# A change to a kernel

A Trainium2 kernel in raw Bass. Each change is traced through the code before it is run; then its result is given, and at the end why.

## The inputs

From the reference program:

~~~python
D_MODEL = 1024
BATCH = 1
SEQ = 2048
DEPTH = 1
MEM_LEN = 256
GLA_HEADS = 4
GLA_DK = D_MODEL // 16
GLA_DV = D_MODEL // 8
GLA_KW = GLA_HEADS * GLA_DK
GLA_WIDTH = GLA_HEADS * GLA_DV
GLA_GATE_RANK = 16
GLA_TAU = 16.0
GLA_CHUNK = 64
CONV_CH = D_MODEL // 4
CONV_WIDTH = 3
XA_HEADS = 4
XA_DH = D_MODEL // 16
XA_WIDTH = XA_HEADS * XA_DH
MIX_WIDTH = GLA_WIDTH + CONV_CH + XA_WIDTH
IN_SIZES = (GLA_KW, GLA_KW, GLA_WIDTH, GLA_WIDTH, GLA_GATE_RANK,
            CONV_CH, CONV_CH, CONV_CH, XA_WIDTH)
IN_COLS = sum(IN_SIZES)
D_FF = 4 * D_MODEL
LN_EPS = 1e-5
RMS_EPS = 1e-6
kernel_name = "hybrid_gla_shortconv_memxattn_deepnorm"
_drawn_inputs = setup_inputs
def setup_inputs(seed: int = 0) -> dict:
    key = jax.random.key(seed)
    ks = jax.random.split(key, 20)
    f32 = jnp.float32
    beta = (8.0 * DEPTH) ** -0.25
    def nrm(k, shape, scale):
        return jax.random.normal(k, shape, f32) * scale
    L = DEPTH
    return {
        "x": jax.random.normal(ks[0], (BATCH, SEQ, D_MODEL), f32),
        "mem": jax.random.normal(ks[1], (BATCH, MEM_LEN, D_MODEL), f32),
        "w_in": nrm(ks[2], (L, D_MODEL, IN_COLS), D_MODEL ** -0.5),
        "w_gate_up": nrm(ks[3], (L, GLA_GATE_RANK, GLA_KW), GLA_GATE_RANK ** -0.5),
        "b_gate": nrm(ks[4], (L, GLA_KW), 0.1),
        "conv_w": nrm(ks[5], (L, CONV_WIDTH, CONV_CH), CONV_WIDTH ** -0.5),
        "gla_norm_g": 1.0 + nrm(ks[6], (L, GLA_DV), 0.02),
        "w_mem_kv": nrm(ks[7], (L, D_MODEL, 2 * XA_WIDTH), D_MODEL ** -0.5),
        "w_out": nrm(ks[8], (L, MIX_WIDTH, D_MODEL), beta * MIX_WIDTH ** -0.5),
        "ln1_g": 1.0 + nrm(ks[9], (L, D_MODEL), 0.02),
        "ln1_b": nrm(ks[10], (L, D_MODEL), 0.02),
        "w_ff1": nrm(ks[11], (L, D_MODEL, D_FF), D_MODEL ** -0.5),
        "w_ff2": nrm(ks[12], (L, D_FF, D_MODEL), beta * D_FF ** -0.5),
        "ln2_g": 1.0 + nrm(ks[13], (L, D_MODEL), 0.02),
        "ln2_b": nrm(ks[14], (L, D_MODEL), 0.02),
    }
def setup_inputs(seed=0):
    import zlib
    import numpy as np
    out = dict(_drawn_inputs(seed))
    spreads = {}
    factors = {'b_gate': 6.1,
     'gla_norm_g': 22.899,
     'ln1_g': 2.734,
     'ln1_b': 2.766,
     'ln2_g': 7.522,
     'ln2_b': 7.883,
     'mem': 3.957,
     'w_mem_kv': 3.886}
    for name, (base, spread) in spreads.items():
        noise = np.random.default_rng([zlib.crc32(name.encode()), seed]).standard_normal(out[name].shape)
        drawn = base * np.exp(spread * noise) if base else spread * noise
        out[name] = __import__('jax').numpy.asarray(drawn.astype(out[name].dtype))
    for name, factor in factors.items():
        out[name] = (out[name] * factor).astype(out[name].dtype)
    return out
~~~

## The kernel

This version passes the check below. Parts that the changes do not touch are left out, as marked.

~~~python
from contextlib import ExitStack
import concourse.bass as bass
from concourse import mybir
F32 = mybir.dt.float32
F32R = mybir.dt.float32r
U8 = mybir.dt.uint8
ALU = mybir.AluOpType
ACT = mybir.ActivationFunctionType
AX_X = mybir.AxisListType.X
P = 128
BLK = 512
CH = 128
NCH = BLK // CH
LEVELS = [1, 2, 4, 8, 16, 32, 64]
DK, DV, HEADS = 64, 128, 4
RANK = 16
LN_EPS, RMS_EPS = 1e-5, 1e-6
ALPHA = 2.0 ** 0.25
TAU = 16.0
RAW = 2
RING = 4
J_OUT_A, J_XQ, J_Q, J_OUT_B, J_K, J_C0, J_H0, J_V = 0, 4, 6, 8, 12, 14, 15, 16
J_B0, J_G0, J_G1, J_C1, J_H1, J_B1, J_G2, J_G3 = range(20, 28)
GATE_TILE = [J_G0, J_G1, J_G2, J_G3]
SC_XT, SC_XA, SC_GLA, SC_USES = 0, 4, 12, 20
# ... lines 26 to 32 stand in the diff
Y_TILE = [6, 7, 4, 0, 1, 5, 2, 3]
class Shared:
    pass
def three_products(pe):
    def three(dst, a_hi, a_lo, b_hi, b_lo, first, last, onto=False):
        pe.matmul(dst, a_hi, b_lo, start=first, stop=False, skip_group_check=onto)
        pe.matmul(dst, a_lo, b_hi, start=False, stop=False, skip_group_check=onto)
        return pe.matmul(dst, a_hi, b_hi, start=False, stop=last, skip_group_check=onto)
    return three
def hybrid_layer(nc, x, mem, w_in, w_gate_up, b_gate, conv_w, gla_norm_g, w_mem_kv, w_out,
                 ln1_g, ln1_b, w_ff1, w_ff2, ln2_g, ln2_b, normed, out):
    S, D = x.shape[1], x.shape[2]
    KT = D // P
    NBLK = S // BLK
# ... lines 47 to 61 left out
    SLOT_COL = {J_Q: 0, J_Q + 1: 128, J_K: 256, J_K + 1: 384, J_XQ: COL_XQ, J_XQ + 1: COL_XQ + 128,
# ... lines 63 to 72 left out
    with ExitStack() as ctx:
        def sb(name, shape, dt=F32):
            return ctx.enter_context(nc.sbuf_tensor(name, shape, dt))
        def sem(name):
            return ctx.enter_context(nc.semaphore(name))
# ... lines 78 to 80 left out
        ident = sb("ident", [P, P])
# ... lines 82 to 93 left out
        with ExitStack() as expand:
            def expand_sb(name, shape, dt=F32):
                return expand.enter_context(nc.sbuf_tensor(name, shape, dt))
# ... lines 97 to 109 left out
            with ExitStack() as early:
                early.enter_context(nc.sbuf_tensor("x_lo_first", [P, 3, 7, 512], F32R))
# ... lines 112 to 116 left out
        with ExitStack() as contract:
            def contract_sb(name, shape, dt=F32):
                return contract.enter_context(nc.sbuf_tensor(name, shape, dt))
# ... lines 120 to 126 left out
        y_hi = sb("y_hi", [P, KT, BLK], F32R)
        y_lo = sb("y_lo", [P, KT, BLK], F32R)
        xT_hi = sb("xT_hi", [P, KT, BLK], F32R)
        xT_lo = sb("xT_lo", [P, KT, BLK], F32R)
        qT = sb("qT", [P, 2, BLK])
        kT = sb("kT", [P, 2, BLK])
        v_rows = sb("v_rows", [P, NCH, HEADS * DV])
        xqT = sb("xqT", [P, 2, BLK])
        u = sb("u", [P, 2, BLK + 2])
        gate = sb("gate", [P, 2, BLK])
        k_dec = sb("k_dec", [P, BLK])
        b_last = sb("b_last", [P, 2, NCH])
# ... lines 139 to 145 stand in the diff
        rr = sb("rr", [P, 2, BLK])
        gin = sb("gin", [P, 2, BLK])
        y_raw = sb("y_raw", [P, 2, BLK])
        xy_raw = sb("xy_raw", [P, 2, BLK])
        xp = sb("xp", [P, 4, M])
        xpT = sb("xpT", [P, 2, 4 * P])
        k_dec_rows = xp[:, 0:2, :].rearrange("p a (b n) -> p (a b) n", n=P)
        probs = xpT[:, 0, 0:2 * CH]
        mkT = sb("mkT", [P, 2, M])
        mv = sb("mv", [P, 2, 256])
        masks = sb("masks", [P, 6, 2 * 64], U8)
# ... lines 157 to 163 left out
        head_sum = few[:, 24:26]
# ... lines 165 to 171 left out
        sc_banks = ctx.enter_context(nc.psum_tensor("sc", [P, 2, 512], F32))
        sc = [sc_banks[:, i, :] for i in range(2)]
        ob = ctx.enter_context(nc.psum_tensor("ob", [P, 512], F32))
# ... lines 175 to 178 left out
        main_free = [sem(f"main_free{i}") for i in range(RING)]
        sc_done = [sem(f"sc_done{i}") for i in range(2)]
        sc_free = [sem(f"sc_free{i}") for i in range(2)]
        ob_done, ob_free = sem("ob_done"), sem("ob_free")
        aux_done, aux_free = sem("aux_done"), sem("aux_free")
        x_landed = [sem(f"x_landed{i}") for i in range(4)]
        res_landed = [sem(f"res_landed{i}") for i in range(4)]
        stored = [sem(f"stored{i}") for i in range(4)]
        mem_landed = [sem(f"mem_landed{i}") for i in range(2)]
        small_landed, const_done, const_step = sem("small_landed"), sem("const_done"), sem("const_step")
        xt_hi_done = sem("xt_hi_done")
        low_hi_done, low_split = sem("low_hi_done"), sem("low_split")
# ... lines 191 to 197 stand in the diff
        act_step, dve_step, xy_copied = sem("act_step"), sem("dve_step"), sem("xy_copied")
        ff.banks, ff.main_banks, ff.sc_banks = [sc[0], sc[1], ob, aux], main_banks, sc_banks
        ff.main, ff.xg_banks = main, [[sc[0], sc[1]], [ob, aux]]
        ff.col_landed = sem("col_landed")
        ff.x_piece_landed = [sem(f"x_piece_landed{i}") for i in range(2)]
        ff.xg_done, ff.x_evac, ff.x_sum = sem("xg_done"), sem("x_evac"), sem("x_sum")
        ff.x_hi_done, ff.x_lo_done = sem("x_hi_done"), sem("x_lo_done")
        ff.w1_landed = [sem(f"w1_landed{i}") for i in range(4)]
        ff.w_sum, ff.slot_used = sem("w_sum"), sem("slot_used")
        ff.sem, ff.raw, ff.w_hi, ff.w_lo, ff.ident, ff.eps_ln = sem, raw, w_hi, w_lo, ident, eps_ln
        ff.hi_done, ff.lo_done, ff.row_used = hi_done, lo_done, row_used
        ff.main_free, ff.main_done, ff.stored = main_free, main_done, stored
        ff.first_slot = 28 * NBLK + 4
        ff.h_dram = nc.dram_tensor("h_dram", (2, 7, 16, P, 512), F32, kind="Internal").ap()
        ff.t_dram = nc.dram_tensor("t_dram", (4, 16, P, 512), F32, kind="Internal").ap()
        ff.xop_dram = nc.dram_tensor("xop_dram", (P, 4, 7, 512), F32, kind="Internal").ap()
        block = ctx.enter_context(nc.Block())
        def mixer_blocks_over(eng):
            eng.wait_ge(lo_done, 28 * NBLK)
            eng.wait_ge(yhi_ready, 8 * NBLK)
            eng.wait_ge(y_ready, 8 * NBLK)
            eng.wait_ge(main_done, 28 * NBLK - 4)
            eng.wait_ge(aux_done, AUX_USES * NBLK)
        def slot_n(t, j):
            if isinstance(t, int) and t == 0 and j < 8:
                return j
            return 28 * t - 4 + j
        def turn(t, j):
            if isinstance(t, int) and t == 0 and j < 8:
                return j // 4
            return 7 * t - 1 + j // 4
        def raw_turn(t, j):
            if isinstance(t, int) and t == 0 and j < 8:
# ... lines 231 to 236 left out
        def level_view(tile, s):
            return tile.rearrange("p (n w) -> p n w", w=2 * s)
        class Steps:
            def __init__(self, eng, semaphore, base):
                self.eng, self.semaphore, self.base, self.count = eng, semaphore, base, 0
            def mark(self, ins):
                ins.then_inc(self.semaphore, 1)
                self.count += 1
            def settle(self):
                self.eng.wait_ge(self.semaphore, self.base + self.count)
        @block.sync
        def _(sp):
            def load(t, j, source):
# ... lines 250 to 252 left out
                dst = raw[:, j % RAW, :].rearrange("p (k n) -> p k n", k=shape[1])
                sp.dma_start(dst, source).then_inc(raw_landed[j % RAW], 16)
            for i in range(4):
                src = wkv_v[:, :, P * i:P * i + P] if i < 2 else wkv_v[:, 4 * (i - 2):4 * (i - 2) + 4, 256:512]
# ... lines 257 to 276 left out
        def _(pool):
            pool.memset(ident[:, :], 0.0).then_inc(const_step, 1)
            pool.dma_start(rows[:, 2, :], mem[0, 0:P, :]).then_inc(mem_landed[0], 16)
            pool.wait_ge(const_step, 1)
            pool.affine_select(out=ident[:, :], in_=ident[:, :], compare_op=ALU.not_equal, fill=1.0, base=0,
                               pattern=[[-1, P]], channel_multiplier=1).then_inc(const_done, 1)
# ... lines 283 to 287 left out
            pool.memset(eps_ln[:, :], LN_EPS).then_inc(const_done, 1)
            for dst, src in ((low_raw, win_v[:, :, COL_LOW:COL_LOW + RANK]),
# ... lines 290 to 293 left out
                with nc.allow_non_contiguous_dma(reason="a few short rows, once"):
                    pool.dma_start(dst, src).then_inc(small_landed, 16)
# ... lines 296 to 299 left out
            for dst, src in ((ff.g1_col, ln1_g), (ff.b1_col, ln1_b)):
                with nc.allow_non_contiguous_dma(reason="one value a partition, once"):
                    pool.dma_start(dst[:, :], src[0].rearrange("(k p) -> p k", p=P)).then_inc(ff.col_landed, 16)
            pool.memset(mask_f, 1.0).then_inc(const_step, 1)
            for m in range(2):
                pool.wait_ge(sc_done[0], m + 1)
                pool.wait_ge(sc_done[1], m + 1)
                pool.dma_start(rows[:, 2 + m, :], x_rows[P * (2 + m):P * (3 + m), :]).then_inc(x_landed[2 + m], 16)
            pool.wait_ge(const_step, 2)
            for l, s in enumerate(LEVELS[:6]):
# ... lines 310 to 313 left out
            for l, s in enumerate(LEVELS[:6]):
# ... lines 315 to 318 left out
            pool.tensor_copy(masks[:, :, 0:64], mask_f)
            pool.tensor_copy(masks[:, :, 64:128], mask_f).then_inc(const_done, 1)
            def load_rows(t, j, landed):
                pool.nop(nofuse=True)
                pool.dma_start(rows[:, j, :], x_rows[bass.ds(BLK * t + P * j, P), :]).then_inc(landed[j], 16)
            def transposed(t, j):
                pool.wait_ge(sc_done[0], SC_USES * t + 2 + SC_XT + j + 1)
                pool.wait_ge(sc_done[1], SC_USES * t + 2 + SC_XT + j + 1)
            def store_normed(t, j):
# ... lines 328 to 350 stand in the diff
                pool.nop(nofuse=True)
                pool.tensor_tensor(y_lo[:, Y_TILE[i], :], src, y_hi[:, Y_TILE[i], :].bitcast(F32), ALU.subtract
                                   ).then_inc(y_ready, 1)
# ... lines 354 to 370 stand in the diff
                    store_normed(t, j)
# ... lines 372 to 378 stand in the diff
                mixer_block(t, t + 1, x_landed)
            mixer_block(NBLK - 1, NBLK - 1, res_landed)
            mixer_blocks_over(pool)
            for j in range(4):
                pool.wait_ge(stored[j], 32)
            for q in range(8):
                if q >= 2:
# ... lines 386 to 392 left out
        def _(pe):
            three = three_products(pe)
            def transposes(u_sc, j):
                for b in range(2):
                    pe.wait_ge(sc_free[b], u_sc)
                    for k in range(4):
                        src = rows[:, j, P * (4 * b + k):P * (4 * b + k) + P]
                        ins = pe.transpose(sc[b][:, P * k:P * k + P], src, ident[:, :])
                    ins.then_inc(sc_done[b], 1)
            def column_quarter(t, j, q):
                if q == 0:
                    pe.wait_ge(lo_done, slot_n(t, j) + 1)
                    pe.wait_ge(main_free[j % 4], turn(t, j))
# ... lines 406 to 415 left out
            def row_piece(t, j0, i, c, a_hi, a_lo, kt0):
# ... lines 417 to 419 left out
                if i == 0:
                    pe.wait_ge(main_free[c], turn(t, j0))
                hi = w_hi[:, j % RING, :].rearrange("p (k n) -> p k n", k=2)
                lo = w_lo[:, j % RING, :].rearrange("p (k n) -> p k n", k=2)
                tok = slice(P * c, P * c + P)
                for k in range(2):
                    ins = three(main[c][:, :], a_hi[:, kt0 + k, tok], a_lo[:, kt0 + k, tok], hi[:, k, :],
# ... lines 427 to 429 left out
                elif c == 3:
                    ins.then_inc(row_used, 1)
            def output_piece(t, j0, i, c):
                if j0 == J_OUT_A and c == 0:
                    pe.wait_ge(y_ready, 8 * (t - 1) + K_READY[i])
                row_piece(t, j0, i, c, y_hi, y_lo, 2 * K_ORDER[i])
            def aux_turn(t, use):
                pe.wait_ge(aux_free, AUX_USES * t + use)
            def transpose_k(t, hp):
                pe.wait_ge(prep_ready, 2 * t + hp + 1)
                aux_turn(t, AUX_GLA + AUX_PAIR * hp)
                for c in range(NCH):
                    ins = pe.transpose(aux[:, P * c:P * c + P], k_dec[:, CH * c:CH * c + CH], ident[:, :])
                ins.then_inc(aux_done, 1)
            def score(t, hp, c):
# ... lines 445 to 454 stand in the diff
                        k_side = k_lev[:, l - 1, tok]
# ... lines 456 to 466 stand in the diff
                for e in range(2):
                    pe.wait_ge(sc_free[e], SC_USES * t + 2 + SC_GLA + 4 * hp + c + 1)
                pe.wait_ge(ob_free, OB_USES * t + OB_GLA + 4 * hp + c)
                aux_turn(t, AUX_GLA + AUX_PAIR * hp + 1 + c)
                if hp == 0:
                    pe.wait_ge(main_free[c], turn(t, J_V) + 1)
                for e in range(2):
                    vh = v_rows[:, c, DV * (2 * hp + e):DV * (2 * hp + e) + DV]
                    pe.matmul(ob[:, DV * e:DV * e + CH], vh, probs[:, CH * e:CH * e + CH], start=True, stop=False)
                    ins = pe.matmul(ob[:, DV * e:DV * e + CH], state[:, hp, e, :], q_dec[:, tok],
                                    start=False, stop=True)
                ins.then_inc(ob_done, 1)
                ins = pe.matmul(aux[:, 0:2 * DV], k_dec_rows[:, c, :], v_rows[:, c, 2 * DV * hp:2 * DV * hp + 2 * DV],
                                start=True, stop=True)
                ins.then_inc(aux_done, 1)
            def mean_square(t, hp, e):
                aux_turn(t, AUX_GLA + AUX_PAIR * hp + 5 + e)
                pe.wait_ge(sq_ready, 4 * t + 2 * hp + e + 1)
                pe.matmul(aux[:, :], ones[:, :], rr[:, e, :], start=True, stop=True).then_inc(aux_done, 1)
            def xattn_score(t, j):
                if j == 0:
                    for i in range(2):
                        pe.wait_ge(main_free[i], turn(t, J_XQ) + 1)
                for e in range(2):
                    pe.wait_ge(sc_free[e], SC_USES * t + 2 + SC_XA + 2 * j)
                    for i in range(2):
                        ins = pe.matmul(sc[e][:, M * i:M * i + M], xqT[64 * e:64 * e + 64, i, P * j:P * j + P],
                                        mkT[64 * e:64 * e + 64, i, :], start=True, stop=True)
                    ins.then_inc(sc_done[e], 1)
            def xattn_transpose(t, j):
                pe.wait_ge(xp_ready, 4 * t + j + 1)
                for m in range(2):
                    pe.wait_ge(sc_free[m], SC_USES * t + 2 + SC_XA + 2 * j + 1)
                    for h in range(4):
                        ins = pe.transpose(sc[m][:, P * h:P * h + P], xp[:, h, P * m:P * m + P], ident[:, :])
                    ins.then_inc(sc_done[m], 1)
            def xattn_attend(t, j):
                pe.wait_ge(sc_free[0], SC_USES * t + 2 + SC_XA + 2 * j + 2)
                pe.wait_ge(sc_free[1], SC_USES * t + 2 + SC_XA + 2 * j + 2)
                pe.wait_ge(ob_free, OB_USES * t + OB_XA + j)
                for i in range(2):
                    for m in range(2):
                        ins = pe.matmul(ob[:, 2 * P * i:2 * P * i + 2 * P], mv[:, m, P * i:P * i + P],
                                        xpT[:, m, 2 * P * i:2 * P * i + 2 * P], start=(m == 0), stop=(m == 1))
                ins.then_inc(ob_done, 1)
            def mixer_block(t, with_out):
                def x_transposes(j):
                    pe.wait_ge(x_landed[j], 16 * (t + 1))
                    transposes(SC_USES * t + 2 + SC_XT + j, j)
# ... lines 516 to 520 left out
                pe.wait_ge(sc_free[0], SC_USES * t + 2 + 4)
                pe.wait_ge(sc_free[1], SC_USES * t + 2 + 4)
# ... lines 523 to 587 left out
            pe.wait_ge(const_done, 1)
# ... lines 589 to 591 left out
            pe.wait_ge(sc_free[0], 2)
            pe.wait_ge(sc_free[1], 2)
# ... lines 594 to 600 left out
            for i in range(2):
                pe.wait_ge(lo_done, 3 + i)
                for m in range(2):
                    for k in range(4):
                        tok = slice(P * m, P * m + P)
# ... lines 606 to 610 left out
            pe.wait_ge(const_done, 2)
# ... lines 612 to 615 left out
            pe.wait_ge(sc_free[0], SC_USES * NBLK + 2)
            pe.wait_ge(sc_free[1], SC_USES * NBLK + 2)
            pe.wait_ge(ob_free, OB_USES * NBLK)
            pe.wait_ge(aux_free, AUX_USES * NBLK)
            for piece in range(32):
                half, i, c = piece // 16, piece // 4 % 4, piece % 4
                if half == 0 and c == 0:
                    pe.wait_ge(y_ready, 8 * (NBLK - 1) + K_READY[i])
# ... lines 624 to 642 left out
        def _(act):
# ... lines 644 to 651 left out
            def xT_part(n, uses, b, j):
                act.wait_ge(sc_done[b], uses + 1)
                act.activation(xT_hi[:, 4 * b:4 * b + 4, P * j:P * j + P],
                               sc[b][:, :].rearrange("p (k n) -> p k n", k=4), ACT.Copy).then_inc(xt_hi_done, 1)
            def gate_in(t, i):
                if i < 2 and isinstance(t, int) and t == 0:
                    act.wait_ge(const_done, 3)
                    return
                if i in (2, 5):
                    j = J_H0 if i == 2 else J_H1
                    act.wait_ge(main_free[j % 4], turn(t, j) + 1)
                else:
                    act.wait_ge(yraw_ready, 6 * t + {0: -1, 1: 0, 3: 2, 4: 3}[i])
            def y_part(t, i):
                if i < 2:
                    if not (isinstance(t, int) and t == 0):
                        tile_done(t, J_OUT_B + 3)
                    src = xy_raw[:, i, :]
                    act.wait_ge(xy_copied, 4 * t + 4)
                    act.wait_ge(ob_free, OB_USES * t + OB_XA + 4)
                else:
                    act.wait_ge(yraw_ready, 6 * t + i - 2 + 1)
                    src = y_raw[:, i % 2, :]
                act.activation(y_hi[:, Y_TILE[i], :], src, ACT.Copy).then_inc(yhi_ready, 1)
            def gate_copy(t, h, steps):
                act.wait_ge(aux_done, AUX_USES * t + AUX_GATE + h + 1)
                act.activation(gate[:, h, :], aux[:, :], ACT.Identity, bias=gate_bias[:, h:h + 1]
                               ).then_inc(aux_free, 1)
                act.wait_ge(aux_free, AUX_USES * t + AUX_GATE + h + 1)
                act.wait_ge(on_ready, 4 * t)
                steps.mark(act.activation(rr[:, h, :], gate[:, h, :], ACT.Abs))
                steps.settle()
                steps.mark(act.activation(rr[:, h, :], rr[:, h, :], ACT.Exp, scale=-1.0))
                steps.settle()
# ... lines 686 to 692 stand in the diff
                    act.activation(view, view, ACT.Exp, scale=1.0 / TAU)
                act.activation(k_top[:, :, :], k_top[:, :, :], ACT.Exp, scale=1.0 / TAU)
                act.activation(k_dec[:, :], k_dec[:, :], ACT.Exp, scale=1.0 / TAU)
                if hp == 1:
                    act.wait_ge(ob_done, OB_USES * t + OB_GLA + 4)
                act.activation(q_dec[:, :], gate[:, hp, :], ACT.Exp, scale=1.0 / TAU)
                act.activation(decay_last[:, :], b_last[:, hp, :], ACT.Exp, scale=1.0 / TAU).then_inc(exp_ready, 1)
            def copy_k_dec(t, hp):
# ... lines 701 to 703 left out
            def copy_o(t, hp, c):
# ... lines 705 to 707 left out
                act.activation(oT[:, :, CH * c:CH * c + CH], ob[:, 0:2 * CH].rearrange("p (e n) -> p e n", e=2),
# ... lines 709 to 714 left out
            def inverse_rms(t, hp, e):
                use = AUX_USES * t + AUX_GLA + AUX_PAIR * hp + 5 + e
                act.wait_ge(aux_done, use + 1)
                act.activation(rr[:, e, :], aux[:, :], ACT.Ln, scale=1.0 / DV, bias=eps_rms[:, :]).then_inc(aux_free, 1)
                act.wait_ge(aux_free, use + 1)
                act.activation(rr[:, e, :], rr[:, e, :], ACT.Exp, scale=-0.5).then_inc(rms_ready, 1)
            def sigmoid(t, g, steps):
                tile_done(t, GATE_TILE[g])
                use = (1, 2, 4, 5)[g]
                gate_in(t, use)
                buf = gin[:, use % 2, :]
                steps.mark(act.activation(buf, main[GATE_TILE[g] % 4][:, :], ACT.Exp, scale=-1.0))
                steps.settle()
                steps.mark(act.activation(buf, buf, ACT.Ln, bias=ones[:, 0:1]))
                steps.settle()
                act.activation(buf, buf, ACT.Exp, scale=-1.0).then_inc(gin_ready, 1)
            def conv_c(t, ch):
# ... lines 732 to 734 left out
                act.activation(gin[:, ch, :], main[j % 4][:, :], ACT.Copy).then_inc(main_free[j % 4], 1)
            def copy_tile(t, j, dst, scale=1.0):
                tile_done(t, j)
                act.activation(dst, main[j % 4][:, :], ACT.Copy, scale=scale).then_inc(main_free[j % 4], 1)
# ... lines 739 to 748 left out
            def mixer_block(t, with_out, steps):
# ... lines 750 to 759 left out
                act.wait_ge(y_ready, 8 * t)
# ... lines 761 to 767 left out
                for j in range(4):
                    act.wait_ge(xmax_ready, 4 * t + j + 1)
                    for e in range(2):
                        act.wait_ge(sc_done[e], SC_USES * t + 2 + SC_XA + 2 * j + 1)
# ... lines 772 to 775 left out
                        ins.then_inc(sc_free[e], 1)
                    act.wait_ge(sc_done[0], SC_USES * t + 2 + SC_XA + 2 * j + 2)
                    act.activation(xpT[:, 0, :], sc[0][:, :], ACT.Copy).then_inc(sc_free[0], 1)
# ... lines 779 to 789 left out
                    for e in range(2):
                        r = slice(64 * e, 64 * e + 64)
                        src = ob[r, :].rearrange("p (i e n) -> p i e n", i=2, e=2)[:, :, e, :]
# ... lines 793 to 863 left out
            for i in range(4):
                act.wait_ge(main_done, i + 1)
                if i < 2:
                    act.activation(mkT[:, i, :], main[i][:, 0:M], ACT.Copy).then_inc(main_free[i], 1)
                    split(0, 4 + i)
                else:
                    act.activation(mv[:, i - 2, :], main[i][:, 0:256], ACT.Copy).then_inc(main_free[i], 1)
            act.wait_ge(const_done, 2)
# ... lines 872 to 907 left out
        def _(dve):
# ... lines 909 to 916 left out
            def xT_part(n, b, j):
                dve.wait_ge(xt_hi_done, n + 1)
                dst = (slice(None), slice(4 * b, 4 * b + 4), slice(P * j, P * j + P))
                dve.tensor_tensor(xT_lo[dst], sc[b][:, :].rearrange("p (k n) -> p k n", k=4), xT_hi[dst].bitcast(F32),
                                  ALU.subtract).then_inc(sc_free[b], 1)
            def log_decays(t, hp, steps):
                dve.wait_ge(soft_ready, 2 * t + hp + 1)
                steps.mark(dve.scalar_tensor_tensor(out=gate[:, hp, :], in0=gate[:, hp, :], scalar=0.0,
                                                    in1=rr[:, hp, :], op0=ALU.min, op1=ALU.subtract))
                steps.settle()
                for c in range(NCH):
                    steps.mark(dve.tensor_tensor_scan(gate[:, hp, CH * c:CH * c + CH], ones[:, :],
                                                      gate[:, hp, CH * c:CH * c + CH], 0.0, ALU.mult, ALU.add))
                steps.settle()
                steps.mark(dve.tensor_copy(b_last[:, hp, :], gate[:, hp, CH - 1:BLK:CH]))
                steps.settle()
            def exponents_q(t, hp):
# ... lines 934 to 940 stand in the diff
                s = LEVELS[l]
                return k_top[:, :, :] if l == 6 else level_view(k_lev[:, l - 1, :], s)[:, :, 0:s]
            def exponents_k(t, hp):
                for l in range(1, 7):
                    s = LEVELS[l]
                    b = level_view(gate[:, hp, :], s)
                    ref = b[:, :, s - 1:s].to_broadcast([P, BLK // (2 * s), s])
                    dve.tensor_tensor(k_side(l), ref, b[:, :, 0:s], ALU.subtract)
                dve.tensor_tensor(k_dec[:, :].rearrange("p (c w) -> p c w", w=CH),
                                  b_last[:, hp, :].unsqueeze(2).to_broadcast([P, NCH, CH]),
                                  gate[:, hp, :].rearrange("p (c w) -> p c w", w=CH), ALU.subtract
                                  ).then_inc(expo_ready, 1)
            def decayed(t, hp):
                for j in (J_Q + hp, J_K + hp):
# ... lines 955 to 962 stand in the diff
                    dve.tensor_tensor(k_side(l), k_side(l), level_view(kT[:, hp, :], s)[:, :, 0:s], ALU.mult)
                dve.tensor_tensor(q_dec[:, :], q_dec[:, :], qT[:, hp, :], ALU.mult)
                dve.tensor_tensor(k_dec[:, :], k_dec[:, :], kT[:, hp, :], ALU.mult).then_inc(prep_ready, 1)
            def mask_scores(t, hp, c, steps):
                use = SC_USES * t + 2 + SC_GLA + 4 * hp + c + 1
                if isinstance(t, int) and t == 0 and hp == 0 and c == 0:
# ... lines 969 to 996 stand in the diff
                    r = slice(64 * e, 64 * e + 64)
                    ins = dve.scalar_tensor_tensor(out=state[r, hp, e, :], in0=state[r, hp, e, :],
                                                   scalar=decay_last[r, c:c + 1], in1=aux[r, DV * e:DV * e + DV],
                                                   op0=ALU.mult, op1=ALU.add)
                ins.then_inc(aux_free, 1)
            def normalise_o(t, hp):
                for e in range(2):
                    dve.wait_ge(rms_ready, 4 * t + 2 * hp + e + 1)
                    dve.scalar_tensor_tensor(out=oT[:, e, :], in0=oT[:, e, :], scalar=rms_g[:, 0:1], in1=rr[:, e, :],
                                             op0=ALU.mult, op1=ALU.mult).then_inc(on_ready, 1)
            def silu(t, g):
                j, use = GATE_TILE[g], (1, 2, 4, 5)[g]
                buf = gin[:, use % 2, :]
                dve.wait_ge(gin_ready, 4 * t + g + 1)
                dve.tensor_tensor(buf, buf, main[j % 4][:, :], ALU.mult).then_inc(main_free[j % 4], 1)
            def y_place(t, i):
                dve.wait_ge(y_ready, 8 * t + max(i - 1, 2))
            def gated(t, g):
                j, use, i = GATE_TILE[g], (1, 2, 4, 5)[g], (3, 4, 6, 7)[g]
                dve.wait_ge(on_ready, 4 * t + g + 1)
                dve.wait_ge(main_free[j % 4], turn(t, j) + 1)
                y_place(t, i)
                dve.tensor_tensor(y_raw[:, i % 2, :], oT[:, g % 2, :], gin[:, use % 2, :], ALU.mult
                                  ).then_inc(yraw_ready, 1)
            def conv_input(t, ch, j, steps):
                steps.mark(dve.tensor_copy(u[:, ch, 0:2], u[:, ch, BLK:BLK + 2]))
                steps.settle()
                tile_done(t, j)
                c_tile = J_C0 if ch == 0 else J_C1
                dve.wait_ge(main_free[c_tile % 4], turn(t, c_tile) + 1)
                dve.tensor_tensor(u[:, ch, 2:BLK + 2], gin[:, ch, :], main[j % 4][:, :], ALU.mult
                                  ).then_inc(main_free[j % 4], 1)
            def conv(t, ch, j, steps):
                acc = y_raw[:, ch, :]
                h_tile = J_H0 if ch == 0 else J_H1
                dve.wait_ge(main_free[h_tile % 4], turn(t, h_tile) + 1)
                y_place(t, 2 + 3 * ch)
                steps.mark(dve.tensor_scalar(acc, u[:, ch, 0:BLK], taps[:, ch, 0:1], None, ALU.mult))
                for w in (1, 2):
                    steps.settle()
                    steps.mark(dve.scalar_tensor_tensor(out=acc, in0=u[:, ch, w:w + BLK], scalar=taps[:, ch, w:w + 1],
# ... lines 1038 to 1040 left out
                dve.tensor_tensor(acc, acc, main[j % 4][:, :], ALU.mult).then_inc(yraw_ready, 1)
                dve.wait_ge(yraw_ready, 6 * t + 3 * ch + 1)
                dve.tensor_copy(xmax[:, 0:1], main[j % 4][:, 0:1]).then_inc(main_free[j % 4], 1)
            def output_tile(t, j0, half, c):
# ... lines 1045 to 1047 left out
                dst = rows[:, c, 512 * half:512 * half + 512]
                dve.scalar_tensor_tensor(out=dst, in0=dst, scalar=ALPHA, in1=main[c][:, :],
                                         op0=ALU.mult, op1=ALU.add).then_inc(main_free[c], 1)
            def statistics(t, j0, c, steps):
                dve.wait_ge(main_free[c], turn(t, j0) + 1)
# ... lines 1053 to 1058 left out
                dve.tensor_scalar(nmean[:, c:c + 1], mvar[:, c, 0:1], -1.0, None, ALU.mult).then_inc(ln_stats, 1)
            def softmax_max(t, j, steps):
                for e in range(2):
                    dve.wait_ge(sc_done[e], SC_USES * t + 2 + SC_XA + 2 * j + 1)
# ... lines 1063 to 1065 left out
                dve.tensor_scalar(xnmax[:, :], xmax[:, :], -1.0, None, ALU.mult).then_inc(xmax_ready, 1)
            def softmax_norm(t, j, steps):
                for e in range(2):
                    dve.wait_ge(sc_free[e], SC_USES * t + 2 + SC_XA + 2 * j + 1)
# ... lines 1070 to 1074 left out
            def mixer_block(t, with_out, steps):
# ... lines 1076 to 1089 left out
                for j in range(4):
# ... lines 1091 to 1102 left out
                    dve.wait_ge(sc_done[1], SC_USES * t + 2 + SC_XA + 2 * j + 2)
                    dve.tensor_copy(xpT[:, 1, :], sc[1][:, :]).then_inc(sc_free[1], 1)
# ... lines 1105 to 1157 left out
                mask_scores(t, 1, 3, steps)
                conv(t, 1, J_B1, steps)
                update_state(t, 1, 3)
                next_split(t, J_B1)
                silu(t, 2)
                next_split(t, J_G2)
                normalise_o(t, 1)
                gated(t, 2)
# ... lines 1166 to 1172 stand in the diff
            for e in range(2):
                for h in range(2):
                    dve.memset(head_sum[64 * e:64 * e + 64, h:h + 1], float(e == h))
            split(0, 0)
            split(0, 1)
            for m in range(2):
                for b in range(2):
                    xT_part(2 * m + b, b, m)
            split(0, 2)
            split(0, 3)
# ... lines 1183 to 1187 left out
            dve.wait_ge(const_done, 2)
            steps = Steps(dve, dve_step, 0)
            mixer_block(0, False, steps)
            assert steps.count == DVE_STEPS_FIRST, steps.count
            for t in range(1, NBLK):
                steps = Steps(dve, dve_step, DVE_STEPS_FIRST + DVE_STEPS * (t - 1))
                mixer_block(t, True, steps)
                assert steps.count == DVE_STEPS, steps.count
            steps = Steps(dve, dve_step, DVE_STEPS_FIRST + DVE_STEPS * (NBLK - 1))
# ... lines 1197 to 1230 left out
HALF_CHUNKS, CHUNKS, PRODUCTS = 8, 16, 7
EXPAND_SLOTS = PRODUCTS * CHUNKS
X_OF = (0, 4, 5, 3, 1, 2, 6)
X_STEPS = 8
PIECE_USE = (0, 0, 1, 1, 2, 2, 3, 4)
# ... lines 1236 to 1246 left out
def load_x_piece(eng, ff, normed, q, half, at):
    dst = ff.x_piece_of[at][:, :].rearrange("p (k a j n) -> p k a j n", k=2, a=2, j=2)
    quarter, kt = q % 2, q // 2 % 4
    for k in range(2):
        t0 = 1024 * half + 512 * k + 256 * quarter
        for j in range(2):
            src = normed[t0:t0 + 256, 512 * j + P * kt:512 * j + P * kt + P].rearrange("(a p) n -> p a n", p=P)
            eng.dma_start(dst[:, k, :, j, :], src).then_inc(ff.x_piece_landed[at], 16)
def x_transposes(pe, ff, q):
    at = piece_set(q)
    banks = ff.xg_banks[q % 2] if q < X_STEPS else ff.xg_banks[1]
    use = PIECE_USE[q] if q < X_STEPS else q - 3
    src = ff.x_piece_of[at][:, :].rearrange("p (t j n) -> p t j n", t=4, j=2)
    pe.wait_ge(ff.x_piece_landed[at], 64 * (use + 1))
# ... lines 1261 to 1268 left out
def x_evacuate(act, ff, q):
    at, kt = piece_set(q), q // 2 % 4
# ... lines 1271 to 1276 left out
    for j in range(2):
        act.wait_ge(ff.xg_done, 2 * q + j + 1)
        act.activation(ops[:, 512 * j:512 * j + 512], banks[j][:, :], ACT.Identity,
                       scale=ff.g1_col[:, 4 * j + kt:4 * j + kt + 1], bias=ff.b1_col[:, 4 * j + kt:4 * j + kt + 1]
# ... lines 1281 to 1291 left out
def x_parts(ff, q):
    kt, tok = q // 2, slice(256 * (q % 2), 256 * (q % 2) + 256)
# ... lines 1294 to 1314 left out
    elif o in (0, 5, 6):
# ... lines 1316 to 1351 left out
def feed_forward(nc, block, ff, w1_v, w2_rows, normed, out_rows, ln1_g, ln1_b, ln2_g, ln2_b, HALF, NT):
    sem, acc = ff.sem, ff.acc
# ... lines 1354 to 1384 left out
        at, o = (slice(2 * (r % 2), 2 * (r % 2) + 2), X_OF[r // 2])
# ... lines 1386 to 1394 left out
    def _(sp):
        def store(chunk, p):
            dst = ff.h_dram[chunk // HALF_CHUNKS, p, 2 * (chunk % HALF_CHUNKS):2 * (chunk % HALF_CHUNKS) + 2, :, :]
            sp.dma_start(dst.rearrange("f p n -> p f n"), h_tile[p][:, :, :]).then_inc(h_stored[p], 16)
        def load(hf, p, k):
# ... lines 1400 to 1404 left out
            dst, landed = ff.w_raw[s % 4], ff.fb_landed[s % 4]
            sp.dma_start(dst[:, 0:512], ff.h_dram[hf, p, k, :, :]).then_inc(landed, 16)
            row = 512 * (k // 2) + P * (k % 2)
            if p in (1, 2, 4, 6):
# ... lines 1409 to 1411 left out
                src = ff.t_dram[t, k, :, :]
            else:
                j, d = {0: (0, 0), 3: (1, 1), 5: (1, 0)}[p]
                src = w2_rows[row + 256 * j:row + 256 * j + P, 512 * d:512 * d + 512]
            sp.dma_start(dst[:, 512:1024], src).then_inc(landed, 16)
# ... lines 1417 to 1462 left out
    def _(pool):
        for chunk in range(HALF_CHUNKS):
# ... lines 1465 to 1468 left out
            kt, tok = chunk // 2, slice(256 * (chunk % 2), 256 * (chunk % 2) + 256)
# ... lines 1470 to 1502 left out
        for dst, src in ((g1_row, ln1_g), (b1_row, ln1_b), (g2_row, ln2_g), (b2_row, ln2_b)):
            pool.dma_start(dst[:, :], src.to_broadcast([P, dst.shape[1]])).then_inc(row_landed, 16)
# ... lines 1505 to 1509 left out
        for row in (g1_row, b1_row):
            pool.tensor_scalar(row[:, :], row[:, :], ALPHA, None, ALU.mult).then_inc(row_scaled, 1)
        pool.wait_ge(row_scaled, 2)
        def init(hf):
            for i, (c, d) in enumerate(INIT_ORDER):
                cols = slice(512 * d, 512 * d + 512)
# ... lines 1516 to 1521 left out
        def finish(hf, c):
            n = NT * hf + c + 1
            pool.wait_ge(ln_out, n)
            pool.tensor_tensor(acc[hf][:, c, :], acc[hf][:, c, :], g2_row[:, :], ALU.mult).then_inc(scale_step, 1)
# ... lines 1526 to 1539 left out
    def _(pe):
        three = three_products(pe)
        def expand(chunk):
            a, b = pairs[chunk % 2], pairs[1 - chunk % 2]
            for o in range(PRODUCTS):
# ... lines 1545 to 1554 left out
                elif o == 1 and chunk == 0:
                    pe.wait_ge(ff.main_free[0], FIRST // 4)
                    pe.wait_ge(ff.main_free[1], FIRST // 4)
# ... lines 1558 to 1565 left out
                for f in range(2):
                    cols = slice(P * f, P * f + P)
# ... lines 1568 to 1576 left out
        def piece(hf, p, k, t):
            n = FIRST + EXPAND_SLOTS + CONTRACT_SLOTS * hf + KF * p + k
            bank = groups[(hf + p) % 2 if p < 6 else hf][t]
            tok = slice(P * t, P * t + P)
# ... lines 1581 to 1583 left out
        def contract(hf, p):
            if hf == 0 and p == 0:
                pe.wait_ge(z_done, 3 * CHUNKS)
            elif hf == 0 and p == 1:
                pe.wait_ge(z21_read, CHUNKS)
                pe.wait_ge(ff.main_free[2], FIRST // 4)
                pe.wait_ge(ff.main_free[3], FIRST // 4)
# ... lines 1591 to 1610 left out
    def _(act):
        def snapshot(chunk, i, src):
# ... lines 1613 to 1619 left out
            act.activation(tile[:, :, :], src[:, :, :], ACT.Copy).then_inc(snap_done, 1)
# ... lines 1621 to 1630 left out
        def normalise(hf, c):
# ... lines 1632 to 1634 left out
            act.activation(rstd[:, c:c + 1], rstd[:, c:c + 1], ACT.Exp, scale=-0.5).then_inc(ln_step, 1)
# ... lines 1636 to 1695 left out
    def _(dve):
        def statistics(hf, c, n):
# ... lines 1698 to 1703 left out
            dve.tensor_scalar(nmean[:, c:c + 1], mvar[:, c, 0:1], -1.0, None, ALU.mult).then_inc(ln_stats, 1)
        def completed(chunk, i, src, tile):
            dve.wait_ge(slot_used, PRODUCTS * chunk + 4 + i)
            dve.wait_ge(snap_done, 3 * chunk + 3)
            dve.tensor_tensor(tile[:, :, :], src[:, :, :], tile[:, :, :], ALU.add).then_inc(z_done, 1)
# ... lines 1709 to 1720 left out
        def add(hf, p, t):
            c, d, dst = acc_tile(hf, p, t)
# ... lines 1723 to 1726 left out
            dve.tensor_tensor(dst, dst, bank[:, :], ALU.add).then_inc(fo_free, 1)
# ... lines 1728 to 1788 left out
        for i, c in enumerate(range(TAIL, NT)):
            dve.wait_ge(ln_out, NT + c + 1)
            dve.tensor_tensor(acc[1][:, c, :], acc[1][:, c, :], g2_row[:, :], ALU.mult).then_inc(tail_step, 1)
# ... lines 1792 to 1807 left out
    B, S, D = inputs["x"].shape
# ... lines 1809 to 1813 left out
~~~

## The check

Each version is built for the chip and then run in the instruction-level simulator with its race detector on. The run must end, and the outputs must be finite and agree with the reference within bounds. A version can fail by a data race, a semaphore race, a deadlock, NaN or inf, wrong values, a read of memory that it has not written, or a refusal by the build. The simulator fills memory that was never written with NaN and refuses most reads of bytes that still belong to an earlier tile. The race detector takes semaphore waits and drains, with what follows from them, as order. Queue order serves between TensorE's matmuls and transposes, except in the row-tile case below; on another engine it does not order a compute instruction's write after an earlier compute instruction's read, whatever the distance. It also counts as data races, when nothing orders them, two engines on one PSUM bank and 32-partition quadrant, reads included; two matmuls from different row tiles of one tiling mode into one bank and quadrant; and two Pool instructions in which different Q7 cores both read or both write the same 16 partitions, the cores being counted from each operand's start partition. A wait on an engine's compute instruction covers its earlier compute instructions. Most reads of SBUF or PSUM bytes last written under another tensor's name are refused, padding included.

## Change 1, to the kernel above

~~~diff
--- before.py
+++ after.py
@@ -26,7 +26,7 @@
 OB_XA, OB_GLA, OB_USES = 0, 4, 12
 AUX_LOW, AUX_GATE, AUX_GLA, AUX_PAIR, AUX_USES = 0, 1, 3, 7, 17
 ACT_STEPS_FIRST, ACT_STEPS = 12, 24
-DVE_STEPS_FIRST, DVE_STEPS = 88, 100
+DVE_STEPS_FIRST, DVE_STEPS = 96, 108
 K_ORDER = [3, 0, 2, 1]
 K_READY = [2, 5, 6, 8]
 ROWS_USED_B = 34
@@ -139,7 +139,7 @@
         decay_last = sb("decay_last", [P, NCH])
         k_lev = sb("k_lev", [P, 5, BLK])
         k_top = sb("k_top", [P, NCH, 64])
-        q_lev = sb("q_lev", [P, 7, 2, BLK // 2])
+        q_lev = sb("q_lev", [P, 7, BLK // 2])
         q_dec = sb("q_dec", [P, BLK])
         state = sb("state", [P, 2, 2, DV])
         oT = sb("oT", [P, 2, BLK])
@@ -191,7 +191,6 @@
         ln_stats, ln_rstd, ln_out = sem("ln_stats"), sem("ln_rstd"), sem("ln_out")
         soft_ready = sem("soft_ready")
         expo_ready, exp_ready, prep_ready = sem("expo_ready"), sem("exp_ready"), sem("prep_ready")
-        high_step, high_ready = sem("high_step"), sem("high_ready")
         sq_ready, rms_ready, on_ready = sem("sq_ready"), sem("rms_ready"), sem("on_ready")
         gin_ready, yraw_ready, yhi_ready, y_ready = sem("gin_ready"), sem("yraw_ready"), sem("yhi_ready"), sem("y_ready")
         xmax_ready, xp_ready = sem("xmax_ready"), sem("xp_ready")
@@ -328,23 +327,6 @@
                 pool.wait_ge(ln_out, 4 * (t - 1) + j + 1)
                 pool.nop(nofuse=True)
                 pool.dma_start(normed[bass.ds(BLK * (t - 1) + P * j, P), :], rows[:, j, :]).then_inc(stored[j], 16)
-            def decayed_high(t, hp):
-                if isinstance(t, int) and t == 0 and hp == 0:
-                    pool.wait_ge(const_done, 3)
-                else:
-                    pool.wait_ge(y_ready, 8 * t + 2 * hp)
-                pool.wait_ge(main_free[(J_Q + hp) % 4], turn(t, J_Q + hp) + 1)
-                pool.wait_ge(exp_ready, 4 * t + 2 * hp + 1)
-                pool.nop(nofuse=True)
-                r = slice(64, P)
-                for l, s in enumerate(LEVELS):
-                    pool.tensor_tensor(q_lev[r, l, 1, :].rearrange("p (n w) -> p n w", w=s),
-                                       q_lev[r, l, 0, :].rearrange("p (n w) -> p n w", w=s),
-                                       level_view(qT[r, hp, :], s)[:, :, s:2 * s], ALU.mult).then_inc(high_step, 1)
-                pool.wait_ge(high_step, 14 * t + 7 * hp + 7)
-                pool.nop(nofuse=True)
-                pool.memset(q_lev[r, :, 0, :], 0.0).then_inc(high_ready, 1)
-                pool.wait_ge(high_ready, 2 * t + hp + 1)
             def y_low(t, i):
                 src = xy_raw[:, i, :] if i < 2 else y_raw[:, i % 2, :]
                 pool.wait_ge(yhi_ready, 8 * t + i + 1)
@@ -354,17 +336,15 @@
             for j in range(4):
                 transposed(0, j)
                 load_rows(1, j, x_landed)
-            decayed_high(0, 0)
+            pool.wait_ge(const_done, 3)
             y_low(0, 0)
             y_low(0, 1)
-            decayed_high(0, 1)
             for i in range(2, 8):
                 y_low(0, i)
             def mixer_block(t, next_t, landed):
                 for j in range(4):
                     transposed(t, j)
                     load_rows(t - 1, j, res_landed)
-                decayed_high(t, 0)
                 y_low(t, 0)
                 y_low(t, 1)
                 for j in range(4):
@@ -372,7 +352,6 @@
                 for j in range(4):
                     pool.wait_ge(stored[j], 16 * t)
                     load_rows(next_t, j, landed)
-                decayed_high(t, 1)
                 for i in range(2, 8):
                     y_low(t, i)
             for t in range(1, NBLK - 1):
@@ -445,10 +424,9 @@
                 tok = slice(CH * c, CH * c + CH)
                 if c == 0:
                     pe.wait_ge(prep_ready, 2 * t + hp + 1)
-                    pe.wait_ge(high_ready, 2 * t + hp + 1)
+                for e in range(2):
+                    pe.wait_ge(sc_free[e], SC_USES * t + 2 + SC_GLA + 4 * hp + c)
                 for l in range(7):
-                    if l % 4 == 0:
-                        pe.wait_ge(sc_free[l // 4], SC_USES * t + 2 + SC_GLA + 4 * hp + c)
                     if l == 0:
                         k_side = kT[:, hp, tok]
                     elif l < 6:
@@ -456,11 +434,13 @@
                     else:
                         k_side = k_top[:, c, :]
                     rows_out = P if l < 6 else 64
-                    ins = pe.matmul(sc[l // 4][0:rows_out, P * (l % 4):P * (l % 4) + P], k_side,
-                                    q_lev[:, l, :, 64 * c:64 * c + 64], start=True, stop=True)
-                    if l == 3:
-                        ins.then_inc(sc_done[0], 1)
-                pe.matmul(sc[1][:, 384:386], gate[:, hp, tok], head_sum[:, :], start=True, stop=True
+                    for e in range(2):
+                        head = slice(64 * e, 64 * e + 64)
+                        ins = pe.matmul(sc[e][0:rows_out, 64 * l:64 * l + 64], k_side[head, :],
+                                        q_lev[head, l, 64 * c:64 * c + 64], start=True, stop=True)
+                        if l == 6 and e == 0:
+                            ins.then_inc(sc_done[0], 1)
+                pe.matmul(sc[1][:, 448:450], gate[:, hp, tok], head_sum[:, :], start=True, stop=True
                           ).then_inc(sc_done[1], 1)
             def attend(t, hp, c):
                 tok = slice(CH * c, CH * c + CH)
@@ -686,7 +666,7 @@
                 act.activation(rr[:, h, :], rr[:, h, :], ACT.Ln, bias=ones[:, 0:1]).then_inc(soft_ready, 1)
             def exponentials(t, hp):
                 act.wait_ge(expo_ready, 4 * t + 2 * hp + 1)
-                act.activation(q_lev[:, :, 0, :], q_lev[:, :, 0, :], ACT.Exp, scale=1.0 / TAU).then_inc(exp_ready, 1)
+                act.activation(q_lev[:, :, :], q_lev[:, :, :], ACT.Exp, scale=1.0 / TAU).then_inc(exp_ready, 1)
                 act.wait_ge(expo_ready, 4 * t + 2 * hp + 2)
                 for l in range(1, 6):
                     view = level_view(k_lev[:, l - 1, :], LEVELS[l])[:, :, 0:LEVELS[l]]
@@ -934,7 +914,7 @@
                 for l, s in enumerate(LEVELS):
                     b = level_view(gate[:, hp, :], s)
                     ref = b[:, :, s - 1:s].to_broadcast([P, BLK // (2 * s), s])
-                    ins = dve.tensor_tensor(q_lev[:, l, 0, :].rearrange("p (n w) -> p n w", w=s), b[:, :, s:2 * s], ref,
+                    ins = dve.tensor_tensor(q_lev[:, l, :].rearrange("p (n w) -> p n w", w=s), b[:, :, s:2 * s], ref,
                                             ALU.subtract)
                 ins.then_inc(expo_ready, 1)
             def k_side(l):
@@ -955,8 +935,8 @@
                     dve.wait_ge(main_free[j % 4], turn(t, j) + 1)
                 dve.wait_ge(exp_ready, 4 * t + 2 * hp + 1)
                 for l, s in enumerate(LEVELS):
-                    dst = q_lev[0:64, l, 0, :].rearrange("p (n w) -> p n w", w=s)
-                    dve.tensor_tensor(dst, dst, level_view(qT[0:64, hp, :], s)[:, :, s:2 * s], ALU.mult)
+                    dst = q_lev[:, l, :].rearrange("p (n w) -> p n w", w=s)
+                    dve.tensor_tensor(dst, dst, level_view(qT[:, hp, :], s)[:, :, s:2 * s], ALU.mult)
                 dve.wait_ge(exp_ready, 4 * t + 2 * hp + 2)
                 dve.tensor_tensor(gate[:, hp, :], qT[:, hp, :], kT[:, hp, :], ALU.mult)
                 for l, s in enumerate(LEVELS[1:], 1):
@@ -969,28 +949,22 @@
                     dve.wait_ge(const_done, 3)
                 dve.wait_ge(sc_done[1], use)
                 for e in range(2):
-                    steps.mark(dve.tensor_scalar(probs[:, CH * e:CH * e + CH], ident[:, :], sc[1][:, 384 + e:385 + e],
+                    steps.mark(dve.tensor_scalar(probs[:, CH * e:CH * e + CH], ident[:, :], sc[1][:, 448 + e:449 + e],
                                                  None, ALU.mult))
                 steps.settle()
-                steps.mark(dve.tensor_copy(level_view(probs[0:64, :], 64)[:, :, 64:128],
-                                           sc[1][0:64, 256:384].rearrange("p (e n) -> p e n", e=2)))
                 dve.wait_ge(sc_done[0], use)
+                steps.mark(dve.tensor_copy(level_view(probs[0:64, :], 64)[:, :, 64:128], sc_banks[0:64, :, 384:448]))
                 for l, s in enumerate(LEVELS[:6]):
-                    if l == 4:
-                        dve.wait_ge(sc_free[0], use)
-                    else:
-                        steps.settle()
+                    steps.settle()
                     dve.nop(nofuse=True)
-                    ins = dve.copy_predicated(level_view(probs, s)[:, :, s:2 * s],
-                                              masks[:, l, :].rearrange("p (n w) -> p n w", w=s),
-                                              sc[l // 4][:, P * (l % 4):P * (l % 4) + P].rearrange(
-                                                  "p (n w) -> p n w", w=s))
-                    if l == 3:
-                        ins.then_inc(sc_free[0], 1)
-                    elif l == 5:
-                        ins.then_inc(sc_free[1], 1)
-                    else:
-                        steps.mark(ins)
+                    dst = probs.rearrange("p (e n w) -> p e n w", e=2, w=2 * s)[:, :, :, s:2 * s]
+                    mask = masks[:, l, :].rearrange("p (e n w) -> p e n w", e=2, w=s)
+                    src = sc_banks[:, :, 64 * l:64 * l + 64].rearrange("p e (n w) -> p e n w", w=s)
+                    if l < 5:
+                        steps.mark(dve.copy_predicated(dst, mask, src))
+                        continue
+                    for e in range(2):
+                        dve.copy_predicated(dst[:, e], mask[:, e], src[:, e]).then_inc(sc_free[e], 1)
             def update_state(t, hp, c):
                 dve.wait_ge(aux_done, AUX_USES * t + AUX_GLA + AUX_PAIR * hp + 1 + c + 1)
                 for e in range(2):
@@ -1166,7 +1140,6 @@
                 silu(t, 3)
                 gated(t, 3)
                 next_split(t, J_G3)
-            dve.memset(q_lev[:, :, 1, :], 0.0)
             dve.memset(k_lev[:, :, :], 0.0)
             dve.memset(state[:, :, :, :], 0.0)
             dve.memset(u[:, :, :], 0.0)
~~~

### Trace

1. Hunks in order.
 - `DVE_STEPS_FIRST, DVE_STEPS`: 88, 100 become 96, 108.
 - `q_lev`: `[P, 7, 2, 256]` becomes `[P, 7, 256]`; the block-zero slot goes.
 - `high_step`, `high_ready` are dropped.
 - Pool: `decayed_high` and its four call sites go; one `const_done` wait takes the first place.
 - PE `score`: per level, two matmuls on partitions 0-63 and 64-127, into `sc[0]` and `sc[1]`, columns 64l to 64l+63; decay sums move to 448:450.
 - ACT `exponentials`: Exp over all of the smaller `q_lev`.
 - DVE `exponents_q`, `decayed`: new index, all 128 partitions.
 - DVE `mask_scores`: two-bank operands, new marks and `sc_free` increments.
 - The `q_lev` memset goes.

2. Step counter. Does the asserted count match? Old `mask_scores` marks: two `tensor_scalar`, one `tensor_copy`, and levels 0, 1, 2, 4, so 7. New: two, one, and levels 0 to 4, so 8. There are two head pairs and four chunks, 8 calls per block: +8. 88+8=96 and 100+8=108, as written. Blocks t>=1 take their base from the same constants.

3. `q_lev` shape and first writes. Level l has (n w) with n=512/(2s), w=s, so 256 columns; chunk c owns 64c to 64c+63 since a chunk of 128 tokens has 64 upper-half tokens at every level (s=1: 64 of width 1; s=8: 8 of width 8; s=64: one of width 64). The PE slice `q_lev[head, l, 64 * c:64 * c + 64]` therefore gets chunk c, for c=3 columns 192 to 255. `exponents_q` writes all seven levels and all partitions before `expo_ready`; Exp reads exactly that. The removed memset only filled slot 1, which no line now reads.

4. Ready signals. Does losing `high_ready` let PE read an undecayed upper half? `decayed` now multiplies `q_lev[:, l, :]` on all 128 partitions after `dve.wait_ge(exp_ready, 4 * t + 2 * hp + 1)`, and the later k_dec product carries `prep_ready`. PE waits `prep_ready` 2t+hp+1 at c=0: 1, 2, then 3 for t=1. A wait on that instruction covers the earlier DVE ones. qT is covered by the printed loop waiting for `main_free` of J_Q+hp and J_K+hp.

5. Overwrite of `q_lev` for hp=1. PE reads of hp=0 chunk 3 end before `sc_done[0]` (l=6, e=0) and `sc_done[1]` (decay sum, after all e=1 matmuls) reach that use. `mask_scores(t, 0, 3)` waits both on DVE. The place of `exponents_q` in the DVE body is left out, but the printed change leaves its position and the events that release it alone: formerly `sc_done[1]` was the final matmul, and still is.

6. Pool without `decayed_high`. Which waits leave with it? `const_done` 3 is kept by the new line. The `y_ready` wait was on Pool's own earlier work; `main_free` and `exp_ready` guarded qT and q_lev, which Pool no longer touches. y_lo[6] at `y_low(t, 0)`: PE reads it in block t for the t-1 output. `y_low` waits `yhi_ready` 8t+1, and ACT's `y_part(t, 0)` first takes `tile_done(t, J_OUT_B + 3)`, which closes that write after read. xy_raw's next writer waits `y_ready` 8t. Row loads keep `transposed` and `stored`. The dropped Pool instructions began at partition 64; the printed Pool tensor ops after the constants start at 0, so no core crossing arises.

7. PE row tiles. Partitions 0-63 and 64-127 are different row tiles, which can run at once. Do they meet in a bank? e=0 writes only `sc[0]`, e=1 only `sc[1]`, for l=0, 3 and 6 alike. The Trainium skill's PSUM page says two writes from different row tiles of one tiling mode into one bank and quadrant collide; here the banks differ. At l=6, 64 output partitions change the column size, not the row tile. The decay-sum matmul uses all 128 rows into `sc[1]` after 64-row ones: that is another tiling mode, not a second row tile of one, and its columns 448:450 lie past 384:448.

8. Accumulate bits. Every score matmul is `start=True, stop=True` into its own columns; clearing the bank's bits leaves data, and nothing later accumulates there. Operands are fp32, K=64 at partitions 0 or 64, N=64: the form `xattn_score` also has at these starts. Bank width: 450 of 512 columns used.

9. `mask_scores` reads. For use u: `sc_done[1]` precedes columns 448 and 449 of `sc[1]`; `sc_done[0]` precedes `sc_banks[0:64, :, 384:448]`. Both banks are complete before any two-bank read. Is an unwritten PSUM byte read? Level 6 wrote only partitions 0-63 and only those are copied; levels 0-5 wrote 128. Unused columns 448+ of `sc[0]` are not read.

10. Shapes of the predicated copy. s=1: dst [P,2,64,1], mask [P,2,64,1], src [P,2,64,1]. s=8: [P,2,8,8] each. s=32: [P,2,2,32], then per e [P,2,32]. dst covers head e at 128e, matching the mask's duplicate 64-column halves and bank e of src. Three free dims per operand: the skill's DVE page names three-tensor instructions with 3-D patterns, so the count fits. One instruction spanning PSUM banks is something the errata page allows; only src is in PSUM. The old mask layout was head-major too, so values agree.

11. Order within `mask_scores`. The diagonal writes settle before the 64-level copy, and each level settles before its copy. The two l=5 copies write disjoint halves of probs and need no order between them.

12. Semaphores of banks. l=5 gives `sc_free[0]` then `sc_free[1]` one each per use, so SC_USES stays 20. After `sc_free[0]`, PE may write `sc[0]`; the DVE instruction still running reads only `sc[1]`, and the two-bank reads came earlier and are covered. `attend` waits both, so probs is complete. Could the later `sc_free[0]` make a cycle? `score` c waits for uses up to c-1, whose masking needs only matmuls of c-1; chunk 0 of hp=0 waits on the cross-attention uses, chunk 0 of hp=1 on chunk 3 of hp=0, c=3 on chunk 2. No loop forms.

13. Memory. `q_lev` shrinks by 7·256·4 = 7168 bytes, moving later mixer tensors down over the released feed-forward area. Does a feed-forward early write now hit a live mixer tensor, such as the statistics in `few`? Most of the feed-forward layout and some of the tail waits are left out; y_hi and y_lo, live in the tail, come before `q_lev` and do not move. The printed lines show no clash.

14. Weighing. The riskiest new access is the two-bank copy in `mask_scores`, closed by the paired waits on `sc_done[1]` and `sc_done[0]`; the row-tile pair is closed by one bank per head. The remaining doubt is the shifted addresses and the 3-D operand. The forecast is a pass.

Verdict before the run: it passes the check (chance of passing: 77 in 100).

### Result

The version passed the check. It also gave the right result on a Trainium2 chip.

## Why change 1 passed

A near version failed with a data race:

~~~text
PsumBankConflict: PSUM bank conflict (core 0): PE WRITE(sc) and the earlier PE WRITE(sc) both use PSUM bank 4, partitions 0-31, and nothing orders them: the earlier instruction is PE instruction #495 and engine PE is only synchronized with PE instructions through #418. PSUM collision: two Tensor Engine matmuls from different row tiles (stationary operands at SBUF partitions 0 and 64, tiling mode 64x128) write the same PSUM bank quadrant (partitions 0-127 and 0-127) without ordering. The PE array runs different row tiles of one tiling mode concurrently; on trn2 this is NRT error 1004 (PSUM_COLLISION) at 4 or more fp32 columns per matmul and silently wrong sums at 1-2 columns.
[cut]
~~~

From that version to this one (the hunks that bear on the fault; 4 others are left out):

~~~diff
--- before.py
+++ after.py
@@ -425,7 +425,7 @@
                 if c == 0:
                     pe.wait_ge(prep_ready, 2 * t + hp + 1)
+                for e in range(2):
+                    pe.wait_ge(sc_free[e], SC_USES * t + 2 + SC_GLA + 4 * hp + c)
                 for l in range(7):
-                    if l % 4 == 0:
-                        pe.wait_ge(sc_free[l // 4], SC_USES * t + 2 + SC_GLA + 4 * hp + c)
                     if l == 0:
                         k_side = kT[:, hp, tok]
@@ -436,10 +436,10 @@
                     rows_out = P if l < 6 else 64
                     for e in range(2):
-                        head, cols = slice(64 * e, 64 * e + 64), P * (l % 4) + 64 * e
-                        ins = pe.matmul(sc[l // 4][0:rows_out, cols:cols + 64], k_side[head, :],
+                        head = slice(64 * e, 64 * e + 64)
+                        ins = pe.matmul(sc[e][0:rows_out, 64 * l:64 * l + 64], k_side[head, :],
                                         q_lev[head, l, 64 * c:64 * c + 64], start=True, stop=True)
-                    if l == 3:
-                        ins.then_inc(sc_done[0], 1)
-                pe.matmul(sc[1][:, 384:386], gate[:, hp, tok], head_sum[:, :], start=True, stop=True
+                        if l == 6 and e == 0:
+                            ins.then_inc(sc_done[0], 1)
+                pe.matmul(sc[1][:, 448:450], gate[:, hp, tok], head_sum[:, :], start=True, stop=True
                           ).then_inc(sc_done[1], 1)
             def attend(t, hp, c):
@@ -951,31 +950,25 @@
                 dve.wait_ge(sc_done[1], use)
                 for e in range(2):
-                    steps.mark(dve.tensor_scalar(probs[:, CH * e:CH * e + CH], ident[:, :], sc[1][:, 384 + e:385 + e],
+                    steps.mark(dve.tensor_scalar(probs[:, CH * e:CH * e + CH], ident[:, :], sc[1][:, 448 + e:449 + e],
                                                  None, ALU.mult))
                 steps.settle()
-                steps.mark(dve.tensor_copy(level_view(probs[0:64, :], 64)[:, :, 64:128],
-                                           sc[1][0:64, 256:384].rearrange("p (e n) -> p e n", e=2)))
                 dve.wait_ge(sc_done[0], use)
+                steps.mark(dve.tensor_copy(level_view(probs[0:64, :], 64)[:, :, 64:128], sc_banks[0:64, :, 384:448]))
                 for l, s in enumerate(LEVELS[:6]):
-                    if l == 4:
-                        dve.wait_ge(sc_free[0], use)
-                    else:
-                        steps.settle()
+                    steps.settle()
                     dve.nop(nofuse=True)
-                    ins = dve.copy_predicated(level_view(probs, s)[:, :, s:2 * s],
-                                              masks[:, l, :].rearrange("p (n w) -> p n w", w=s),
-                                              sc[l // 4][:, P * (l % 4):P * (l % 4) + P].rearrange(
-                                                  "p (n w) -> p n w", w=s))
-                    if l == 3:
-                        ins.then_inc(sc_free[0], 1)
-                    elif l == 5:
-                        ins.then_inc(sc_free[1], 1)
-                    else:
-                        steps.mark(ins)
+                    dst = probs.rearrange("p (e n w) -> p e n w", e=2, w=2 * s)[:, :, :, s:2 * s]
+                    mask = masks[:, l, :].rearrange("p (e n w) -> p e n w", e=2, w=s)
+                    src = sc_banks[:, :, 64 * l:64 * l + 64].rearrange("p e (n w) -> p e n w", w=s)
+                    if l < 5:
+                        steps.mark(dve.copy_predicated(dst, mask, src))
+                        continue
+                    for e in range(2):
+                        dve.copy_predicated(dst[:, e], mask[:, e], src[:, e]).then_inc(sc_free[e], 1)
             def update_state(t, hp, c):
                 dve.wait_ge(aux_done, AUX_USES * t + AUX_GLA + AUX_PAIR * hp + 1 + c + 1)
                 for e in range(2):
                     r = slice(64 * e, 64 * e + 64)
-                    ins = dve.scalar_tensor_tensor(out=state[r, hp, :], in0=state[r, hp, :],
+                    ins = dve.scalar_tensor_tensor(out=state[r, hp, e, :], in0=state[r, hp, e, :],
                                                    scalar=decay_last[r, c:c + 1], in1=aux[r, DV * e:DV * e + DV],
                                                    op0=ALU.mult, op1=ALU.add)
~~~

The kernel could most easily have broken in `score`. Each level is now two matmuls, with stationary operands `k_side[head, :]` at partitions 0-63 and 64-127, which are two row tiles. The PE may run them concurrently, and queue order does not separate them.

The rule comes from the Trainium skill's PSUM page and from the message: different row tiles of one tiling mode must not write one bank and quadrant unordered. The line that keeps it right is the destination `sc[e][0:rows_out, 64 * l:64 * l + 64]`, which gives each head its own bank at all seven levels.

The near version wrote `sc[l // 4][0:rows_out, cols:cols + 64]`, so both heads of a level shared a bank. Its message names stationary operands at partitions 0 and 64, mode 64x128, PSUM bank 4 and PE instruction #495. Both writes cover partitions 0-127, so `rows_out` was `P` and the level was below 6; likely the two heads of one level, as the message names neither. The unchanged `score` used all 128 partitions per matmul.

The reader follows the layout. Both `sc_done` waits precede `src = sc_banks[:, :, 64 * l:64 * l + 64]`, and `.then_inc(sc_free[e], 1)` releases each bank after its last read.

The trace in hindsight. The forecast was right. Step 7 decided it: `sc[e]` gives each row tile its own bank, which is the fault in the near version's message.

Step 8 is false in "K=64 at partitions 0 or 64, N=64: the form `xattn_score` also has": that call streams `mkT[64 * e:64 * e + 64, i, :]`, `M` = 256 columns, not 64. The partition starts do match.

Steps 1, 5 and 7 wrongly call the matmul into `sc[1][:, 448:450]` a decay sum: `decayed` has by then overwritten `gate[:, hp, :]` with the product of `qT` and `kT`, so it gives the diagonal scores of the two heads. The order argued for it is unaffected.

Step 2's recount holds: 7 marks become 8, over 8 calls, so 96 and 108.

Step 13 rested on the left-out feed-forward layout, step 5 on the unseen place of `exponents_q`, step 6 partly on the unseen body of `tile_done`, and step 10's operand limit on a page line that does not name `copy_predicated`. The result settles these doubts for this version, and the chip run gave the right result.

To carry over. When one full-height matmul is split into matmuls on partitions 0-63 and 64-127, check that the two row tiles write different PSUM banks, or that something other than PE queue order separates them. Then check that the reader and its bank releases follow the new layout.
